# Hybrid attention layer with adaptive norm, three-branch and sliding-window mixers, gates

A Trainium2 kernel in Tile, and a series of changes to it. Each change is traced through the code, then its result is given.

The kernel normalises and modulates the input, splits it into high and low parts `hh` and `hl`, and runs four attention units: mixer B for two groups, then mixer A for two groups with branches "slc", "win" and "cmp". Each unit walks eight tiles of 128 queries; TensorE forms scores and weighted sums in PSUM, ScalarE and VectorE evacuate them, and `finish` leaves the heads for the DRAM blocks `o_dram`. In the units of mixer A, gate and merge projections run in between as `pieces`, which `pump` traces once `done[0]`, the column count divided by 2400, reaches their share of `whole[u]`. Working tiles come from pool `kq` by tag, with eight "q" slots, six "kt" slots and one "sp" slot. Recorded accesses to tiles, slot releases, and explicit edges made by `chain` and `after` order the engines and the DMAs.

## The inputs

The reference program's inputs, by name, type and shape:

~~~text
x: float32 [1, 1024, 1024]
c: float32 [1, 1024]
w_ada: float32 [1, 1024, 3072]
b_ada: float32 [1, 3072]
g_pre: float32 [1, 1024]
g_post: float32 [1, 1024]
w_in: float32 [1, 1024, 5144]
pe_cmp_k: float32 [1, 32, 64]
pe_cmp_v: float32 [1, 32, 64]
w_cmp_k1: float32 [1, 2048, 256]
w_cmp_k2: float32 [1, 256, 64]
w_cmp_v1: float32 [1, 2048, 256]
w_cmp_v2: float32 [1, 256, 64]
w_o_nsa: float32 [1, 512, 1024]
w_o_swa: float32 [1, 512, 1024]
w_out: float32 [1, 1024, 1024]
sinks: float32 [1, 8]
~~~

## The kernel

This version passes the check below. Parts that the changes do not touch are left out, as marked.

~~~python
from contextlib import ExitStack
import concourse.bass as bass
import concourse.tile as tile
from concourse import mybir
from concourse.masks import make_identity
F32 = mybir.dt.float32
F32R = mybir.dt.float32r
AF = mybir.ActivationFunctionType
ALU = mybir.AluOpType
PSUM = bass.MemoryType.PSUM
DRAM = bass.MemoryType.DRAM
P = 128
D = 1024
S = 1024
HS = 512
KC = D // P
NT = S // P
EPS = 1e-6
LATE = (0.5, 0.5)
LAG = 4
WARM = (7, 6, 3, 1, 1)
WBUFS = 6
AHEAD = 3
PRIO = 1500
BIGF = 3.0e38
OFF_QA, OFF_KC, OFF_VC, OFF_KS, OFF_VS, OFF_KW, OFF_VW = 0, 512, 640, 768, 896, 1024, 1152
OFF_GN, OFF_ZA, OFF_QB, OFF_KB, OFF_VB, OFF_ZB, OFF_MG = 1280, 1304, 1816, 2328, 2456, 2584, 3096
def w_blocks():
    names, cols = [], []
    def add(name, pieces):
        names.append(name)
        cols.append(pieces)
    add("KB", [(OFF_KB, 128)])
    add("KCR", [(OFF_KC, 128)])
# ... lines 35 to 42 left out
    for k in range(4):
        add(f"ZA{k}", [(OFF_ZA + k * 128, 128)])
    for k in range(4):
        add(f"ZB{k}", [(OFF_ZB + k * 128, 128)])
    for m in range(8):
        add(f"MA{m}", [(OFF_MG + m * 128, 128)])
        add(f"MB{m}", [(OFF_MG + 1024 + m * 128, 128)])
    return names, cols
W_NAMES, W_COLS = w_blocks()
PAIRS = [("ZA0", "ZA1"), ("ZA2", "ZA3")] + [(f"MA{2 * m}", f"MA{2 * m + 1}") for m in range(4)] + [(f"MB{m + 4}", f"MB{m}") for m in range(4)]
NP = len(PAIRS)
RAW = ((2, 3, 4, 5), (0, 1, 6, 7), (8, 9))
SUMS = ((0, 1), (2, 3), (4, 5, 6, 7), (8, 9))
NMID = 4
GATED = (((0, 4), (8, 8)), ((0, 8), (6, 8)))
LOOK = 3
W_IDX = {n: i for i, n in enumerate(W_NAMES)}
def hybrid_kernel(tc, io, out):
    nc = tc.nc
    es = ExitStack()
    main = es.enter_context(tc.tile_pool(name="main", bufs=1))
    wp = es.enter_context(tc.tile_pool(name="wp", bufs=2))
    sm = es.enter_context(tc.tile_pool(name="sm", bufs=1, side="right"))
    dram = es.enter_context(tc.tile_pool(name="dram", bufs=1, space=DRAM))
    ps = es.enter_context(tc.tile_pool(name="ps", bufs=1, space=PSUM))
    BANKS = {"s": 3, "pt": 2, "pv": 1, "pj": 2}
    def bank(tag):
        return ps.tile([P, 512], F32, tag=tag, name=f"b_{tag}", bufs=BANKS[tag])
    last = {}
    def chain(tag, ins):
        if tag in last and last[tag].ins.engine == ins.ins.engine:
            tc.add_manual_dep(
                ins.ins, last[tag].ins.name,
                mybir.DependencyInfo(mybir.DependencyClass.NoSync, mybir.DependencyReason.DATA), reason=tag)
        last[tag] = ins
    marks = []
    hold = [None]
    ended = []
    done = [0.0]
    owed = []
    def mark(ins, columns):
        for o in [o for o in owed if o[0] <= done[0]]:
            after(ins, o[1])
            owed.remove(o)
        marks.append((done[0], ins))
        done[0] += columns / 2400
    def held(at):
        return next((ins for d, ins in reversed(marks) if d <= at), marks[0][1])
    def after(ins, other):
        tc.add_manual_dep(
            ins.ins, other.ins.name,
            mybir.DependencyInfo(mybir.DependencyClass.NoSync, mybir.DependencyReason.DATA), reason="pace")
    cyc = [0]
    def anybank():
        order = ["s", "pt", "pj", "s", "pv", "pt", "s", "pj"]
        cyc[0] += 1
        return bank(order[cyc[0] % 8])
    main.tile([P, 96], F32, name="pad")
    ident = main.tile([P, P], F32, name="ident")
    make_identity(nc, ident)
    ones = main.tile([P, P], F32, name="ones")
    nc.vector.memset(ones, 1.0)
    neg1 = sm.tile([P, 1], F32, name="neg1")
    nc.vector.memset(neg1, -0.5)
    smalls = sm.tile([P, 64], F32, name="smalls")
# ... lines 108 to 110 left out
    nsink = sm.tile([P, 8], F32, name="nsink")
    nc.vector.tensor_scalar(nsink, smalls[:, 40:48], -1.0, None, ALU.mult)
    cvalid = smalls[:, 48:49]
    mod = sm.tile([P, 24], F32, name="mod")
    amod = sm.tile([P, 8], F32, name="amod")
    gates = sm.tile([P, NT, 3, 2, 4], F32, name="gates")
    hh = [[main.tile([P, HS], F32R, name=f"hh{k}", tag=f"hh{k}_{n}") for n in range(2)] for k in range(KC)]
    hl = [[main.tile([P, HS], F32R, name=f"hl{k}", tag=f"hl{k}_{n}") for n in range(2)] for k in range(KC)]
    o_dram = [dram.tile([P, S], F32, name=f"od{k}", tag=f"od{k}") for k in range(8)]
    KH = KC // 2
    s_dram = [{n: dram.tile([P, KH, P], F32, name=f"s{n}{p}", tag=f"s{n}{p}") for n in ("S1", "S2", "S3", "S4")}
              for p in range(NP)]
    x_dram, u_dram, e_dram = ([dram.tile([P, HS], F32, name=f"{n}d{p}", tag=f"{n}d{p}") for p in range(NP)]
                              for n in "xue")
    h_dram = [dram.tile([P, HS], F32, name=f"h1d{k}", tag=f"h1d{k}") for k in range(KC)]
    t_dram = {n: [dram.tile([P, HS], F32, name=f"{n}d{k}", tag=f"{n}d{k}") for k in range(KH)]
              for n in ("T1", "T2", "T3", "T4")}
    def quarter_of(name, j):
        return io["w_blk"][W_IDX[name]][:, KH * j : KH * j + KH, :]
    def raw_half(src, shape=(P, KH, P)):
        raw = wp.tile(shape, F32, name="wraw", tag="wraw", bufs=3)
        chain("wraw", nc.sync.dma_start(raw, src))
        return raw, shape
    cast_count = [0]
    def split_half(raw, shape, low=None):
        wh = wp.tile(shape, F32R, name="wh", tag="wh", bufs=WBUFS)
        wl = wp.tile(shape, F32R, name="wl", tag="wl", bufs=WBUFS)
        if low is None and hold[0] is None and not ended:
            cast_count[0] += 1
            if cast_count[0] < 3:
                after(ins := nc.vector.tensor_copy(wh, raw), last["dve"])
                last["cast"] = ins
            else:
# ... lines 144 to 152 left out
        return wh, wl
    def load_half(src, shape=(P, KH, P), low=None):
        return split_half(*raw_half(src, shape), low=low)
    def load_block_raw(name):
        src = io["w_blk"][W_IDX[name]]
        return [raw_half(src[:, KH * j : KH * j + KH, :]) for j in range(2)]
    def load_block(name, low=None):
        return [split_half(*raw, low=low) for raw in load_block_raw(name)]
# ... lines 161 to 178 left out
    vp = attn_es.enter_context(tc.tile_pool(name="vp", bufs=1))
    V = [vp.tile([P, 6, 2, 64], F32R, name=f"V{i}", tag=f"V{i}") for i in range(NT)]
    kc2 = vp.tile([P, 2, 2, 64], F32R, name="kc2")
# ... lines 182 to 188 left out
    def f_products(k, j, t, w):
        wh, wl = (x[:, j * P : j * P + P] for x in w)
        return [
            lambda: nc.tensor.matmul(t, lhsT=wh, rhs=hh[k][0], start=(k == 0), stop=False),
            lambda: nc.tensor.matmul(t, lhsT=wl, rhs=hh[k][0], start=False, stop=False),
            lambda: nc.tensor.matmul(t, lhsT=wh, rhs=hl[k][0], start=False, stop=(k == KC - 1))]
# ... lines 195 to 203 left out
    def dve(ins):
        chain("dve", ins)
        return ins
    def act(ins):
        chain("act", ins)
        return ins
# ... lines 210 to 217 left out
    def form_gates(half):
        ge = gates[:, 4 * half : 4 * half + 4].rearrange("p i b g r -> p (i b g r)")
        after(nc.scalar.activation(ge, ge, AF.Exp, scale=-1.0), last["act"])
# ... lines 221 to 230 left out
    vw_pool = vw_es.enter_context(tc.tile_pool(name="vw", bufs=1, side="right", reuse_waits="tile"))
    with tc.tile_pool(name="pro", bufs=1, reuse_waits="tile") as pro:
        def load(tile, src):
            chain("ld", nc.sync.dma_start(tile, src))
            return tile
        def new_wa():
            return pro.tile([P, D], F32, name="wa", tag="wa", bufs=4)
        def ada(blk, wa):
            dve(nc.vector.tensor_tensor_reduce(
                out=wa, in0=wa, in1=cb, scale=1.0, scalar=smalls[:, 8 + blk : 9 + blk],
                op0=ALU.mult, op1=ALU.add, accum_out=mod[:, blk : blk + 1]))
        def first_high(k, raw):
            wv = vw_pool.tile([P, 408], F32R, name="wvh", tag=f"wvh{k}")
            wf = wp.tile([P, 384], F32R, name="wh", tag="wh", bufs=WBUFS)
            act(nc.scalar.copy(wv, raw[:, :408]))
            chain("wh", act(nc.scalar.copy(wf, raw[:, 408:])))
            return wv, wf
        def first_low(k, raw, high):
            wv = vw_pool.tile([P, 408], F32R, name="wvl", tag=f"wvl{k}")
            wf = wp.tile([P, 384], F32R, name="wl", tag="wl", bufs=WBUFS)
# ... lines 251 to 254 left out
        def keep_warm(n):
            for _ in range(n):
                chain("kout", nc.tensor.matmul(spare[:, 128:256], lhsT=ones, rhs=ones, start=True, stop=True))
        def unit(xh, k, rstd):
            dve(nc.vector.scalar_tensor_tensor(xh, xh, g_pre[:, k : k + 1], rstd, ALU.mult, ALU.mult))
        def adapt_high(half, k, src, t):
            sc, sh = (amod if half == 0 else mod[:, 8:])[:, k : k + 1], mod[:, k : k + 1]
            act(nc.scalar.activation(hh[k][half], src, AF.Identity, bias=sh, scale=sc))
            act(nc.scalar.activation(t, src, AF.Identity, bias=sh, scale=sc))
        def adapt_low(half, k, t):
            dve(nc.vector.tensor_tensor(hl[k][half], t, hh[k][half].bitcast(F32), ALU.subtract))
        eps = sm.tile([P, 1], F32, name="eps")
        nc.vector.memset(eps, EPS)
        def row_scales(sums):
            ms = sm.tile([P, 4], F32, name="ms", tag="ms", bufs=2)
            act(nc.scalar.activation(ms, sums, AF.Sqrt, scale=1.0 / D, bias=eps))
            dve(nc.vector.reciprocal(ms, ms))
            dg = pro.tile([P, 4, P], F32, name="dgr", tag="dgr", bufs=1)
# ... lines 273 to 276 left out
        rows = [pro.tile([P, D], F32, name="xr", tag="xr", bufs=4) for _ in range(4)]
        raws = [pro.tile([P, 408 + 384], F32, name="wfr", tag="wfr", bufs=2) for _ in range(2)]
# ... lines 279 to 281 left out
        cb = pro.tile([P, D], F32, name="cb")
        def turn(k, tiles, t):
            for i in tiles:
                chain("kout", nc.tensor.transpose(t[:, i * P : i * P + P], rows[i][:, k * P : k * P + P], ident))
# ... lines 286 to 294 left out
        def load_first(k):
            raw = raws[k] if k < 2 else pro.tile([P, 408 + 384], F32, name="wfr", tag="wfr", bufs=2)
            return load(raw, io["w_first"][k])
        def loads(k):
            return load_ada(8 + k), load_ada(k), load_first(k)
        def condition(k, was):
            ada(8 + k, was[0])
            ada(k, was[1])
            modulate(k)
        def modulate(k):
            dve(nc.vector.tensor_tensor(amod[:, k : k + 1], mod[:, 8 + k : 9 + k], g_pre[:, k : k + 1], ALU.mult))
        with tc.high_priority():
            nc.scalar.dma_start(cb[0:1, :], io["c"].unsqueeze(0))
            act(nc.scalar.activation(sm.tile([P, 1], F32, name="root"), eps, AF.Sqrt))
# ... lines 309 to 321 left out
            for i in range(4):
                junk = pro.tile([P, D], F32, name="junk", tag="junk", bufs=1)
                ss = sm.tile([P, 1], F32, name="ssr", tag="ssr", bufs=4)
# ... lines 325 to 340 left out
            part = sm.tile([P, 1], F32, name="part")
# ... lines 342 to 349 left out
        ss1 = sm.tile([P, 4], F32, name="ss1")
        wh = first_high(0, ld[2])
        xs1 = []
        for k in range(KC):
            nxt = loads(k + 1) if k + 1 < KC else None
            t = pro.tile([P, HS], F32, name="ht", tag="ht", bufs=3)
# ... lines 356 to 384 left out
        for k in range(KC):
            xh = pro.tile([P, HS], F32, name="xh", tag="xh", bufs=8)
# ... lines 387 to 390 left out
        def square(i):
            act(nc.scalar.activation(xn[i], xn[i], AF.Square, accum_out=ss1[:, i : i + 1]))
        def split_v(j):
            lows = []
            wv.append(split_half(*raw_v[j], low=lows))
            lows[0]()
# ... lines 397 to 407 left out
        v_out(2, vb[2])
        sp = bank("s")
        tk = proj_half(wk, 0, lambda: bank("pv"))
        tv = proj_half(wv, 0, lambda: bank("pt"), lambda: nc.tensor.matmul(sp, lhsT=ones, rhs=dg, start=True, stop=True))
        rstd = pro.tile([P, HS], F32, name="rstd", tag="rstd", bufs=1)
        act(nc.scalar.copy(rstd, sp))
        for k in range(2):
            unit(xs1[k], k, rstd)
# ... lines 416 to 426 left out
    kq = attn_es.enter_context(tc.tile_pool(name="kq", bufs=1, reuse_waits="tile"))
    vc2 = kq.tile([P, 2, 2, 2, 64], F32R, name="vc2")
    Q = {}
    K = {}
    def q_block(mixer, g, p, half, w, t=None, act=lambda i: i, dve=lambda i: i):
        if t is None:
            t = proj_half(w, half, lambda: bank("pj"))
        for r in range(2):
            h = 4 * g + 2 * p + r
            qs = -(2.0 ** (h + 1)) / 8.0
            q = kq.tile([P, HS], F32R, name="q", tag="q", bufs=8)
# ... lines 438 to 442 left out
    def k_block(keys, half, w, t=None, act=lambda i: i, dve=lambda i: i):
        if t is None:
            t = proj_half(w, half, lambda: bank("pj"))
        for r in range(2):
            src = t[64 * r : 64 * r + 64, :]
            pre, tag, bufs = (P, "kts", 8) if keys[r][0] == "slc" or half else (0, "kt", 6)
            khp = kq.tile([P, pre + HS], F32R, name="kh", tag=tag, bufs=bufs)
            klp = kq.tile([P, pre + HS], F32R, name="kl", tag=tag, bufs=bufs)
            kh, kl = khp[:, pre:], klp[:, pre:]
            hi, lo = kh[64 * r : 64 * r + 64, :], kl[64 * r : 64 * r + 64, :]
            chain(tag, act(nc.scalar.copy(hi, src)))
            if pre and keys[r][0] != "slc":
                before = K[(keys[r], 0)]
                for to, was in zip((khp, klp), before):
                    after(nc.sync.dma_start(to[:, :P].bitcast(F32), was[:, HS - P :].bitcast(F32)), last["pj"])
            elif pre:
                nc.scalar.copy(khp[:, pre - 64 : pre], kc2[:, 0, keys[r][1], :].bitcast(F32))
# ... lines 460 to 465 left out
    def q_fills(mixer, g, half):
        return [lambda p=p: q_block(mixer, g, p, half, load_block(f"Q{mixer}{g}{p}")) for p in range(2)]
    def k_fills(mixer, g, half):
        if mixer == "B":
            return [lambda: k_block([("swa", 0), ("swa", 1)], half, load_block("KB"))]
        return [lambda: k_block([("slc", g), ("win", g)], half, load_block(f"KA{g}"))]
    z_count = [0]
    def z_out(name, half, t):
        if half == 0:
            spilled[name] = dram.tile([P, S], F32, name=f"sp_{name}", tag=f"sp_{name}")
        z_count[0] += 1
        if hold[0] is None and z_count[0] % 3:
            sp = kq.tile([P, HS], F32, name="sp", tag="kt", bufs=6)
        else:
            sp = kq.tile([P, HS], F32, name="sp", tag="sp", bufs=1)
        nc.scalar.activation(sp, t, AF.Tanh, scale=0.5)
        nc.vector.scalar_tensor_tensor(sp, sp, 1.0, t, ALU.add, ALU.mult)
        nc.sync.dma_start(spilled[name][:, half * HS : half * HS + HS], sp)
    def store(dst, tile):
        nc.sync.dma_start(dst, tile)
    def half_of(name, half):
        if name not in spilled:
            spilled[name] = dram.tile([P, S], F32, name=f"sp_{name}", tag=f"sp_{name}")
        return spilled[name][:, half * HS : half * HS + HS]
    def gate_heads(k, cols, z, o):
        src = o_dram[k][:, cols]
        nc.sync.dma_start(o, src)
        nc.gpsimd.tensor_tensor(o, o, z, ALU.mult)
        nc.sync.dma_start(src, o)
    def settle(name, half, tile, th=None):
        if name.startswith("Z"):
            if th is None:
                th = kq.tile([P, HS], F32, name="acc", tag="kt", bufs=6)
            nc.scalar.activation(th, tile, AF.Tanh, scale=0.5)
            nc.vector.scalar_tensor_tensor(tile, th, 1.0, tile, ALU.add, ALU.mult)
            if (name, half) in (("ZA1", 0), ("ZA1", 1), ("ZA3", 0)):
                gate_heads(int(name[2]), slice(half * HS, half * HS + HS), tile, th)
                return
        store(half_of(name, half), tile)
    def raw_ends(p):
        c = {}
        def keep(t):
            c["x"] = kq.tile([P, HS], F32, name="acc", tag="kt", bufs=6)
            nc.scalar.copy(c["x"], t)
            store(x_dram[p], c["x"])
        def whole_(t):
            if hold[0] is None and p % 2:
                sp = kq.tile([P, HS], F32, name="acc", tag="kt", bufs=6)
            else:
                sp = kq.tile([P, HS], F32, name="sp", tag="sp", bufs=1)
            nc.vector.tensor_tensor(sp, c["x"], t, ALU.add)
            settle(PAIRS[p][0], 0, sp, c["x"])
        return keep, whole_
    def raw_half_product(p, j, w, get, between=None):
        t = get()
        for kc in range(KH):
            hi, lo = hh[KH * j + kc][0], hl[KH * j + kc][0]
            ins = nc.tensor.matmul(t, lhsT=w[0][:, kc, :], rhs=hi, start=(kc == 0), stop=False)
            if kc == 0:
                chain("pj", ins)
                if hold[0] is not None:
                    after(ins, hold[0])
                if between:
                    between(ins)
# ... lines 530 to 532 left out
    def z_steps(names, pairs):
        def in_turn_with(ins):
            for earlier in ("mlp", "z"):
                if earlier in last:
                    after(ins, last[earlier])
        blocks = names + [PAIRS[p][0] for p in pairs]
        w = load_block(blocks[0])
        for n, name in enumerate(names):
            for half in range(2):
# ... lines 542 to 554 left out
                z_out(name, half, t)
                if half == 0 and n + 1 < len(blocks):
                    following = load_block(blocks[n + 1])
                yield ins
            w = following
        for n, p in enumerate(pairs):
# ... lines 561 to 568 left out
            w = following
    spilled = {}
    vb = [bank("s") for _ in range(3)]
    for k in range(KC):
# ... lines 573 to 587 left out
    def z_step():
        n = len(z_done)
        z_done.append(next(zs))
        for f in z_work.pop(n, []):
            after(f(), z_done[n])
    def at_mark(n, f):
        z_work.setdefault(n, []).append(f)
    def input_sums(k):
        t = {}
        def fetch(name, kk):
            t[name] = kq.tile([P, HS], F32R, name="q", tag="q", bufs=8).bitcast(F32)
            return nc.sync.dma_start(t[name], h_dram[kk])
        def whole(name, kk):
            t[name] = kq.tile([P, HS], F32R, name="q", tag="q", bufs=8).bitcast(F32)
            return nc.gpsimd.tensor_tensor(t[name], hh[kk][0].bitcast(F32), hl[kk][0].bitcast(F32), ALU.add)
        def form(to, x, y, op_):
            return nc.gpsimd.tensor_tensor(t[to], t[x], t[y], op_)
        def store(name, x):
            return nc.sync.dma_start(t_dram[name][k], t[x])
# ... lines 607 to 613 left out
    gate_part = sm.tile([P, 8], F32, name="gpart")
    gate_c = {}
    def gate_half(h):
        def get():
            gate_c["raw"] = kq.tile([P, HS], F32, name="cg", tag="kt", bufs=6)
            return nc.scalar.dma_start(gate_c["raw"], io["c"][h * HS : h * HS + HS].partition_broadcast(P))
        def place():
            gate_c[h] = bank(("pv", "s")[h])
            return nc.scalar.copy(gate_c[h], gate_c["raw"])
        at_mark(8 * h, get)
        at_mark(2 + 10 * h, place)
    with tc.tile_pool(name="c1", bufs=1, reuse_waits="tile") as c1:
        flats = []
        def gate_sums(n):
            h, j, row = n // 4, n % 4, []
            start = 1 + 5 * (n // 2) + 2 * (n % 2)
            def fetch():
                if n % 2:
                    row.append(c1.tile([P, 2, HS], F32, name="gr", tag="craw", bufs=2))
                else:
                    row.append(kq.tile([P, 2, HS], F32, name="gr", tag="DC"))
                src = io["w_adaT"][(16 + 2 * j) * P : (18 + 2 * j) * P, h * HS : h * HS + HS]
                return nc.scalar.dma_start(row[0], src.rearrange("(r p) t -> p r t", r=2))
            def sum_(r):
                blk, part, wa = 16 + 2 * j + r, gate_part[:, 2 * j + r : 2 * j + r + 1], row[0][:, r]
                return nc.vector.tensor_tensor_reduce(
                    out=wa, in0=wa, in1=gate_c[h], scale=1.0, scalar=part if h else smalls[:, 8 + blk : 9 + blk],
                    op0=ALU.mult, op1=ALU.add, accum_out=mod[:, blk : blk + 1] if h else part)
# ... lines 642 to 651 left out
        raws = [c1.tile([P, 16, 64], F32, name="craw", tag="craw", bufs=2) for _ in range(2)]
        def raw_out(raw, half, t):
            nc.scalar.copy(raw[:, :, 32 * half : 32 * half + 32], t.rearrange("p (b l) -> p l b", l=16))
# ... lines 655 to 658 left out
        def blocks_of(side):
            raw = raws[side]
            pe = sm.tile([P, 16], F32, name="pe", tag="pe", bufs=2)
            after(nc.scalar.dma_start(pe, io["peT"][side]), last["act"])
            flat = c1.tile([P, 16, P], F32, name="flat", tag="flat", bufs=1)
# ... lines 664 to 674 left out
        def split_flat(side, j):
            part = flats[side][:, 8 * j : 8 * j + 8]
            fh, fl = (c1.tile([P, 8, P], F32R, name=f"{x}{j}", tag=f"{x}{j}", bufs=1) for x in ("fh", "fl"))
            after(nc.scalar.copy(fh, part), z_done[-1])
            after(nc.vector.tensor_tensor(fl, part, fh.bitcast(F32), ALU.subtract), last["cast"])
            split_flats[side, j] = fh, fl
        def mlp(side):
# ... lines 682 to 687 left out
            for n in range(8):
                raw = c1.tile([P, HS], F32, name="w1raw", tag="w1raw", bufs=3)
                chain("w1raw", nc.scalar.dma_start(raw, io["w1"][side, n]))
                w1h, w1l = (kq.tile([P, P + HS], F32R, name="w1", tag="kts", bufs=8)[:, :HS] for _ in range(2))
# ... lines 692 to 710 left out
            he = c1.tile([P, 256], F32, name="he", tag="he", bufs=1)
# ... lines 712 to 716 left out
        def mlp_end(side, he):
# ... lines 718 to 721 left out
            h1T = c1.tile([P, 2, 126], F32, name="h1T", tag="h1T", bufs=1)
# ... lines 723 to 726 left out
            if side == 0:
                w2 = c1.tile([P, 2, P], F32, name="w2k", tag="w2")
# ... lines 729 to 733 left out
                kcf = c1.tile([P, 2, 64], F32, name="kcf", tag="cf", bufs=2)
# ... lines 735 to 738 left out
            else:
                w2 = c1.tile([P, 2, 64], F32, name="w2v", tag="w2")
# ... lines 741 to 747 left out
                for par in range(2):
                    vcf = c1.tile([P, 2, 64], F32, name="vcf", tag="cf", bufs=2)
# ... lines 750 to 771 left out
    def pair_sums(p, get):
        steps = [("S1", 3, 2, 3, ALU.add), ("S3", 2, 0, 2, ALU.subtract),
                 ("S2", 0, 3, 0, ALU.subtract), ("S4", 1, 1, 0, ALU.subtract)]
        quads = []
        def load(when):
            quads.extend(get(when))
        def step(name, to, x, y, op_, when):
            after(nc.gpsimd.tensor_tensor(quads[to], quads[x], quads[y], op_), held(when))
            nc.sync.dma_start(s_dram[p][name].rearrange("p k t -> p (k t)"), quads[to])
        return [load] + [lambda when, f=f: step(*f, when) for f in steps]
    nc.vector.tensor_tensor(amod, mod[:, 16:24], g_post, ALU.mult)
    DC = kq.tile([P, S], F32, name="DC", tag="DC")
    after(nc.scalar.dma_start(DC, io["DC"]), last["cast"])
    at = attn_es.enter_context(tc.tile_pool(name="at", bufs=1, reuse_waits="tile"))
    tables = {}
    def load_tables(mixer):
        tab = at.tile([P, HS + P], F32, name="tab", tag="tab", bufs=1)
# ... lines 789 to 802 left out
    def pump():
        while pieces and pieces[0][0] <= done[0]:
            at, f = pieces.pop(0)
            with tc.high_priority(offset=-PRIO):
                f(at)
    cmp_scores = {}
    pcs = []
    for n in range(4):
        pcs.append(at.tile([P, P], F32, name=f"pc{n}", tag=f"pc{n}"))
        nc.vector.memset(pcs[n], 0.0)
    pc_next = [0]
    def pc_pair():
        pc_next[0] += 1
        return pcs[pc_next[0] % 4]
    def scores(mixer, g, i, br):
        half, qo = i // 4, (i % 4) * P
        sums = sm.tile([P, 4], F32, name="sums", tag="sums", bufs=4)
        rr = sm.tile([P, 4], F32, name="rr", tag="rr", bufs=4)
# ... lines 821 to 824 left out
        else:
# ... lines 826 to 837 left out
            mins = sm.tile([P, 3, 4], F32, name="mins", tag="mins", bufs=4)
            last_min = mins[:, n - 1, :]
            rows = []
            if br == "slc":
                minc = sm.tile([P, 4], F32, name="minc", tag="minc", bufs=2)
# ... lines 843 to 847 left out
        for r in range(4):
            h = 4 * g + r
            pump()
            if len(rows) < 4:
                q = Q[(mixer, h, half)][:, qo : qo + P]
                if br != "swa" or r == 0:
                    row = whole_row = at.tile([P, width], F32, name=tag, tag=tag, bufs=4)
# ... lines 855 to 914 left out
    def weigh_pairs(g, pairs, pv):
# ... lines 916 to 922 left out
        ph = at.tile([P, 512], F32R, name="ph", tag="ph", bufs=2)[:, :256]
        pl = at.tile([P, 512], F32R, name="pl", tag="pl", bufs=2)[:, :256]
# ... lines 925 to 932 left out
    def weigh(mixer, g, i, br, tiles, pv, first, last):
# ... lines 934 to 939 left out
        for n, (off, v) in enumerate(todo):
# ... lines 941 to 948 left out
            ph = at.tile([P, 512], F32R, name="ph", tag="ph", bufs=2)
            pl = at.tile([P, 512], F32R, name="pl", tag="pl", bufs=2)
# ... lines 951 to 956 left out
    def finish(mixer, g, i, pv):
        if mixer == "B":
            end = g == 1 and i == NT - 1
            zt = at.tile([64, 512], F32, name="zb", tag="pw", bufs=4)
            ot = at.tile([64, 512], F32, name="ob", tag="zt" if end else "pw", bufs=1 if end else 4)
            zt = zt.rearrange("d (r t) -> d r t", r=4)
        else:
            zt = at.tile([64, 4, P], F32, name="zt", tag="zt", bufs=1)
            ot = at.tile([64, 512], F32, name="ot", tag="ot", bufs=1)
# ... lines 966 to 981 left out
        def __init__(self, src):
            self.src, self.w = src, None
        def load(self):
            if self.w is None:
                self.w = load_half(self.src)
            return self.w
    class Part:
        def __init__(self, weights, rhs, first=None, out=None, before=None):
            self.weights, self.rhs, self.first, self.out, self.before = weights, rhs, first, out, before
            self.stop = out is not None
            self.then = None
# ... lines 993 to 1022 left out
    def h_set(j, half):
        return lambda: [(hh[k][half], hl[k][half]) for k in range(KH * j, KH * j + KH)]
# ... lines 1025 to 1032 left out
    class Late:
        def __init__(self, p):
            self.p = p
        def whole(self):
            w = load_block(PAIRS[self.p][0])
            for j, end in enumerate(raw_ends(self.p)):
                end(raw_half_product(self.p, j, w[j], lambda: bank("pj"))[0])
    def plan_q(mixer, g, half):
        return sum((parts(f"Q{mixer}{g}{p}", [half], lambda name, half, t, p=p: q_block(mixer, g, p, half, None, t))
                    for p in range(2)), [])
    def plan_k(g, half):
        return parts(f"KA{g}", [half], lambda name, half, t: k_block([("slc", g), ("win", g)], half, None, t))
    sets = {}
    def set_load(name, j, half):
        sets[name] = res = []
        for k in range(KH):
            kk = KH * j + k
            pair = [main.tile([P, HS], F32R, name=f"{x}t{kk}", tag=f"{x}{kk}_{half}") for x in ("hh", "hl")]
            nc.sync.dma_start(pair[1].bitcast(F32), t_dram[name][k])
            res.append(pair)
    def set_form(name, ks):
        for k in ks:
            hi, lo = sets[name][k]
            after(nc.scalar.copy(hi, lo.bitcast(F32)), hold[0])
            nc.gpsimd.tensor_tensor(lo, lo.bitcast(F32), hi.bitcast(F32), ALU.subtract)
    def paced_form(name, k, at):
        hold[0] = held(at)
        set_form(name, (k,))
    def ahead_of(part, f):
        was = part.before
        def both():
            f()
            if was:
                was()
        part.before = both
    def t_set(name):
        return lambda: sets[name]
    def behind(part, f):
        part.then = f
# ... lines 1072 to 1079 left out
    def turned_products(p):
        a = PAIRS[p][0]
        c = {}
        def keep(t):
            c["y"] = kq.tile([P, HS], F32, name="acc", tag="kt", bufs=6)
            nc.scalar.copy(c["y"], t)
        def whole_(t):
            x = kq.tile([P, HS], F32, name="acc", tag="kt", bufs=6)
            nc.scalar.copy(x, t)
            store(x_dram[p], x)
            nc.gpsimd.tensor_tensor(c["y"], c["y"], x, ALU.add)
            store(half_of(a, 0), c["y"])
        return (Part(Weights(quarter_of(a, 0)), h_set(0, 0), None, whole_),
                Part(Weights(quarter_of(a, 1)), h_set(1, 0), None, keep))
    def fresh(src):
        t = kq.tile([P, HS], F32, name="acc", tag="kt", bufs=6)
        nc.sync.dma_start(t, src)
        return t
    def middle_products(p, apart=False):
        a = PAIRS[p][0]
        c = {}
        def get():
            c["u"] = fresh(x_dram[p])
        def out_u(t):
            nc.vector.tensor_tensor(c["u"], c["u"], t, ALU.add)
            store(u_dram[p], c["u"])
        def out_e(t):
            c["e"] = kq.tile([P, HS], F32, name="acc", tag="kt", bufs=6)
            nc.vector.tensor_tensor(c["e"], c["u"], t, ALU.add)
            store(e_dram[p], c["e"])
        def out_c(t):
            sp = kq.tile([P, HS], F32, name="sp", tag="sp", bufs=1)
            nc.vector.tensor_tensor(sp, c["e"], t, ALU.add)
            settle(a, 1, sp, c["e"])
        def again():
            c["u"] = fresh(u_dram[p])
        return [Part(Weights(s_dram[p]["S2"]), t_set("T2"), None, out_u, get),
                Part(Weights(s_dram[p]["S1"]), t_set("T1"), None, out_e, again if apart else None),
                Part(Weights(s_dram[p]["S4"]), h_set(1, 1), None, out_c)]
    def last_products(p):
        b = PAIRS[p][1]
        c = {}
        def get():
            c["e"], c["u"] = fresh(e_dram[p]), fresh(u_dram[p])
        def out_7(t):
            nc.vector.tensor_tensor(c["u"], c["u"], t, ALU.add)
            store(u_dram[p], c["u"])
            nc.vector.tensor_tensor(c["e"], c["e"], t, ALU.add)
            settle(b, 1, c["e"])
        def again():
            c["u"] = fresh(u_dram[p])
        def out_4(t):
            nc.vector.tensor_tensor(c["u"], c["u"], t, ALU.add)
            settle(b, 0, c["u"])
        return [Part(Weights(s_dram[p]["S3"]), t_set("T3"), None, out_7, get),
                Part(Weights(quarter_of(b, 1)), t_set("T4"), None, out_4, again)]
    def late_sums(p):
        def get(when):
            res = []
            for name in PAIRS[p]:
                t = at.tile([P, S], F32, name="ps", tag="ps", bufs=4)
                after(nc.sync.dma_start(t.rearrange("p (k t) -> p k t", k=KC), io["w_blk"][W_IDX[name]]), held(when))
                res += [t[:, :HS], t[:, HS:]]
            return res
        return pair_sums(p, get)
    def paced_sums(p):
        def get(when):
            a11, a12 = (kq.tile([P, HS], F32, name="sa", tag="kts", bufs=8) for _ in range(2))
            a21, a22 = (kq.tile([P, HS], F32, name="sb", tag="kt", bufs=6) for _ in range(2))
            for n, t in ((2, a21), (3, a22), (0, a11), (1, a12)):
                after(nc.sync.dma_start(t.rearrange("p (k t) -> p k t", k=KH), quarter_of(PAIRS[p][n // 2], n % 2)),
                      held(when))
            return a11, a12, a21, a22
        return pair_sums(p, get)
    late = [Late(p) for p in RAW[1]]
    n_late = len(late)
    late_done = [0]
    units = [("B", 0), ("B", 1), ("A", 0), ("A", 1)]
    whole = []
    for mixer, g in units:
        columns = 0
        for i in range(NT):
            for br in ["swa"] if mixer == "B" else ["slc", "win", "cmp"]:
                nb = {"swa": min(i, 1), "slc": i, "win": min(i, 4), "cmp": 0}[br] + 1
                columns += 1650 if br == "cmp" else 2048 * nb + 8 * (nb * P + 64 * (br == "slc"))
        whole.append(columns / 2400)
    for u, (mixer, g) in enumerate(units):
        if g == 0:
            load_tables(mixer)
        begun = done[0]
        brs = ["swa"] if mixer == "B" else ["slc", "win", "cmp"]
        tasks = [(i, br) for i in range(NT) for br in brs]
        nt = len(tasks)
        at_step = {}
        def spread(fs, lo, hi):
            for n, f in enumerate(fs):
                at_step.setdefault(int(lo + (hi - lo) * n / len(fs)), []).append(f)
        if mixer == "B":
            own = [] if u == 1 else k_fills(mixer, g, 1)
# ... lines 1179 to 1182 left out
            for n, p in enumerate(SUMS[u]):
                for f, share in zip(late_sums(p), (0.12, 0.3, 0.35, 0.4, 0.45)):
                    pieces.append((begun + whole[u] * (share + 0.42 * n), f))
            pieces.sort(key=lambda x: x[0])
        else:
            if u == 2:
                line = raw_products(RAW[2][:1]) + plan_k(g, 1) + plan_q("A", g, 1)
                q0, q1 = (parts(f"QA1{p}", [0], lambda name, half, t, p=p: q_block("A", 1, p, half, None, t), (1, 0))
                          for p in range(2))
                k1 = parts("KA1", [0], lambda name, half, t: k_block([("slc", 1), ("win", 1)], half, None, t), (1, 0))
                z0, z1 = turned_products(RAW[2][1])
                line += q0 + [z1, q1[0], k1[0], q1[1], k1[1], z0]
                behind(k1[0], lambda: set_load("T2", 1, 0))
# ... lines 1196 to 1199 left out
                for name, first in (("T2", at0 - 1.2), ("T1", at0 + 2)):
                    for k in range(KH):
                        pieces.append((begun + whole[u] * (first + 0.3 * k) / len(line),
                                       lambda at, name=name, k=k: paced_form(name, k, at)))
                for n, p in enumerate(SUMS[u]):
                    for f, share in zip(paced_sums(p), (0.0, 0.05, 0.07, 0.09, 0.11)):
                        pieces.append((begun + whole[u] * (share + 0.085 * n + 0.1), f))
            else:
                line = plan_k(g, 1) + plan_q("A", g, 1)
# ... lines 1209 to 1215 left out
                for n, p in enumerate(SUMS[u]):
                    for f, share in zip(paced_sums(p), (0.0, 0.05, 0.07, 0.09, 0.11)):
                        pieces.append((begun + whole[u] * (share + 0.12 * n + 0.16), f))
                at4 = len(line)
                line += [f[0] for f in e[2:]] + [f[1] for f in e]
                for name, first in (("T3", 8.5), ("T4", at4 + 2.6)):
                    for k in range(KH):
                        pieces.append((begun + whole[u] * (first + 0.35 * k) / len(line),
                                       lambda at, name=name, k=k: paced_form(name, k, at)))
                def earlier_heads(k, cols):
                    def f(at):
                        n = cols.stop - cols.start
                        z, o = (kq.tile([P, HS], F32, name="acc", tag="kt", bufs=6)[:, :n] for _ in range(2))
                        after(nc.sync.dma_start(z, spilled[f"ZA{k}"][:, cols]), held(at))
                        gate_heads(k, cols, z, o)
                    return f
                pieces.append((begun + whole[u] * 0.52, earlier_heads(0, slice(HS, S))))
                pieces.append((begun + whole[u] * 0.67, earlier_heads(3, slice(HS, HS + 256))))
# ... lines 1234 to 1237 left out
            for n, f in enumerate(line):
                ahead = line[n : n + 1 + LOOK]
                for k in range(2):
                    pieces.append((begun + whole[u] * (n + k / 2) / len(line),
                                   lambda at, f=f, k=k, ahead=ahead: f.piece(k, at, ahead)))
            pieces.sort(key=lambda x: x[0])
        prev = None
        pvs = {}
# ... lines 1246 to 1252 left out
        for n, (i, br) in enumerate(tasks):
# ... lines 1254 to 1261 left out
            prev = (i, br, tiles)
            hold[0] = held(done[0] - AHEAD)
            for f in at_step.get(n, []):
                f()
            now = done[0] - begun
            while mixer == "B":
                part = ((late_done[0] + 0.5) / n_late - sum(LATE[:u])) / LATE[u]
                if part > 1 or part * whole[u] > now:
                    break
                hold[0] = held(begun + part * whole[u] - AHEAD)
                late.pop(0).whole()
                late_done[0] += 1
        with tc.high_priority(offset=PRIO):
            second(prev)
        for at, f in pieces:
            f(at)
        pieces.clear()
    hold[0] = None
    ended.append(True)
    attn_es.close()
    with tc.tile_pool(name="ot", bufs=1, reuse_waits="tile") as op:
        oh, ol = {}, {}
        def tmp(tag, bufs=2):
            return op.tile([P, HS], F32, name=tag, tag=tag, bufs=bufs)
        def heads_out(k):
            oh[k] = op.tile([P, S], F32R, name=f"oh{k}", tag=f"oh{k}")
            ol[k] = op.tile([P, S], F32R, name=f"ol{k}", tag=f"ol{k}")
            for half in range(2):
                sl = slice(half * HS, half * HS + HS)
                od = tmp("t1", 3)
                nc.sync.dma_start(od, o_dram[k][:, sl])
                nc.scalar.copy(oh[k][:, sl], od)
                nc.vector.tensor_tensor(ol[k][:, sl], od, oh[k][:, sl].bitcast(F32), ALU.subtract)
        for k in range(4, 8):
            heads_out(k)
        def merge_gate(name, half, dst):
            nc.sync.dma_start(dst, spilled[name][:, half * HS : half * HS + HS])
            nc.scalar.activation(dst, dst, AF.Sigmoid)
        def seam_part(w, rhs):
# ... lines 1301 to 1310 left out
        for n, p in enumerate(range(NP - 4, NP)):
            b = PAIRS[p][1]
            if n < 2:
                both_ = op.tile([P, S], F32, name="sgm", tag=f"ol{3 - n}")
                e, y = both_[:, :HS], both_[:, HS:]
            else:
                e, y = tmp("t2", 4), tmp("t2", 4)
            nc.sync.dma_start(e, e_dram[p])
            nc.sync.dma_start(y, u_dram[p])
            t = seam_part(load_half(s_dram[p]["S3"]), sets["T3"])
# ... lines 1321 to 1348 left out
        ya = [op.tile([P, 4, S], F32, name=f"ym{j}", tag=f"ym{j}") for j in range(2)]
        W = {}
        def w_set(name, k, src, places):
            a, b = places
            W[name, k] = a, b
            return nc.scalar.copy(a, src), nc.gpsimd.tensor_tensor(b, src, a.bitcast(F32), ALU.subtract)
        def w_rows(k):
            rs = [op.tile([P, HS], F32, name="r", tag="r", bufs=7) for _ in range(2)]
            for n in range(2):
                nc.sync.dma_start(rs[n], io["w_out"][k * P : (k + 1) * P, n * HS : n * HS + HS])
            return rs
        def of_h(s, k):
            j, n = (4 * s + k) // 2, (4 * s + k) % 2
            return [main.tile([P, HS], F32R, name=f"{x}w{j}", tag=f"{x}{j}_{n}") for x in ("hh", "hl")]
        def of_heads(tag):
            t = op.tile([P, 2, HS], F32R, name="wt", tag=tag)
            return t[:, 0, :], t[:, 1, :]
# ... lines 1366 to 1398 left out
        def last_set():
            for k in range(4):
                raw = wp.tile([P, HS], F32, name="wraw", tag="wraw", bufs=3)
                nc.sync.dma_start(raw, io["w_out"][(k + 4) * P : (k + 5) * P, lo_])
                for ins, tag in zip(w_set("B21", k, raw, of_heads(f"oh{k}")), ("high", "pool")):
                    after(ins, last[tag])
# ... lines 1405 to 1413 left out
        def split_rows(src, eng):
            a = wp.tile([P, 4, P], F32R, name="wh", tag="wh", bufs=WBUFS)
            b = wp.tile([P, 4, P], F32R, name="wl", tag="wl", bufs=WBUFS)
# ... lines 1417 to 1420 left out
        def row_set(p, name):
            down, up = slice(p * P, p * P + P), slice(HS + p * P, HS + p * P + P)
            A = {"A11": ya[0][:, :, up], "A12": ya[1][:, :, up], "A21": ya[0][:, :, down], "A22": ya[1][:, :, down]}
            A.update({n: sums[p, n] for n in ("S1", "S2") if (p, n) in sums})
            def form(name, x, y, op_):
                s = sums[p, name] = op.tile([P, 4, P], F32, name="t2", tag="t2", bufs=4)
                nc.vector.tensor_tensor(s, A[x], A[y], op_)
                A[name] = s
# ... lines 1429 to 1436 left out
            return split_rows(A[name], nc.vector if name in ("S1", "S4") or p == 0 and name in ("S2", "A22") else nc.gpsimd)
        def product(t, a, name, cols=slice(0, HS)):
            for k in range(4):
                bh, bl = (w[:, cols] for w in W[name, k])
# ... lines 1441 to 1447 left out
        def rows_part(i, j, n, y):
            ns = slice(n * HS, n * HS + HS)
            if j == 0:
                ss = sm.tile([P, 2], F32, name="ss", tag="ss", bufs=4)
# ... lines 1452 to 1462 left out
            rs = sm.tile([P, 1], F32, name="rs", tag="rs", bufs=2)
# ... lines 1464 to 1469 left out
        ends = sm.tile([P, 2], F32, name="ends")
# ... lines 1471 to 1480 left out
        def last_out(i, z):
            ss, done_ = begun_rows[i]
            rs = sm.tile([P, 1], F32, name="rs", tag="rs", bufs=2)
# ... lines 1484 to 1488 left out
        STEPS = [("A11", "B11"), ("S3", "T3"), ("S1", "T1"), ("S2", "T2"), ("A22", "T4"), ("S4", "B22"), ("A12", "B21")]
# ... lines 1490 to 1494 left out
        def sets_to(k):
            while at_set[0] < min(k, len(todo)):
                p, n = todo[at_set[0]][:2]
                ready[p, n] = row_set(p, n)
                at_set[0] += 1
        for m in range(8):
            y = ya[m // 4][:, m % 4, :]
            def emit(sl, ty, sg):
                nc.vector.tensor_tensor(sg, ty, sg, ALU.mult)
                nc.vector.tensor_tensor(y[:, sl], y[:, sl], sg, ALU.add)
# ... lines 1505 to 1510 left out
        ggb = op.tile([P, D], F32, name="ggb", tag="ol0")
        ca = [op.tile([P, 2, HS], F32, name="cx", tag=f"ol{n}") for n in range(1, 4)]
# ... lines 1513 to 1519 left out
        for step, (p, n, wn) in enumerate(todo):
            sets_to(step + 3)
            X, Y, V, Z = spare[p % 2]
# ... lines 1523 to 1536 left out
            elif p == 3 and n == "S2":
                G = tmp("t2", 4)
# ... lines 1539 to 1572 left out
def kernel(**inputs):
# ... lines 1574 to 1587 left out
    def percol(v):
        return v.reshape(-1, P).T
# ... lines 1590 to 1597 left out
    def dist(d, bad):
        return np.where(bad, np.float32(1e30), d.astype(np.float32)).astype(np.float32)
    j = np.arange(S)[None, :]
    d = p + 896 - j
    DC = dist(d, d < 0)
    j = np.arange(HS)[None, :]
    d = 512 + p - j
    DW = dist(d, (d < 0) | (d >= 512))
    j = np.arange(256)[None, :]
    d = 128 + p - j
    DB = dist(d, (d < 0) | (d >= 128))
    d = p - 16 * (np.arange(120)[None, :] - 56) - 31
    DCMP = dist(d, d < 0)
    def lay_w1(w):
        return w.reshape(2, 8, 2, 64, 256).transpose(1, 0, 3, 2, 4).reshape(8, P, HS)
    def lay_pe(w):
        return w.reshape(2, 16, 64).transpose(0, 2, 1).reshape(P, 16)
    def lay_wo(w):
        return w.reshape(4, P, 8, P).transpose(2, 1, 0, 3)
# ... lines 1617 to 1635 left out
    io = {k[3:]: nc.dram_tensor(k, v.shape, mybir.dt.from_np(v.dtype), kind="ExternalInput").ap()
          for k, v in arrays.items()}
    out = nc.dram_tensor("out_0", (S, D), F32, kind="ExternalOutput").ap()
# ... lines 1639 to 1643 left out
~~~

## The check

Each version is built for the chip and then run in the instruction-level simulator with its race detector on. The run must end, and the outputs must be finite and agree with the reference within bounds. A version can fail by a data race (a PSUM bank conflict among them), a semaphore race, a deadlock, NaN or inf, wrong values, a read of memory that it has not written, or a refusal by the build. The simulator fills memory that was never written with NaN and refuses most reads of bytes that still belong to an earlier tile. Tile gives a tile its slot at its first write; tiles of one tag take their slots in the order in which the code first writes them, while other ready work may be reordered; a deadlock over slots is found when the kernel is built.

## Change 1, to the kernel above

This one passes the check and is taken as given; a later change starts from it.

~~~diff
--- before.py
+++ after.py
@@ -54,6 +54,7 @@
 RAW = ((2, 3, 4, 5), (0, 1, 6, 7), (8, 9))
 SUMS = ((0, 1), (2, 3), (4, 5, 6, 7), (8, 9))
 NMID = 4
+AT_ONCE = (("ZA1", 0), ("ZA1", 1), ("ZA3", 0))
 GATED = (((0, 4), (8, 8)), ((0, 8), (6, 8)))
 LOOK = 3
 W_IDX = {n: i for i, n in enumerate(W_NAMES)}
@@ -487,19 +488,24 @@
         if name not in spilled:
             spilled[name] = dram.tile([P, S], F32, name=f"sp_{name}", tag=f"sp_{name}")
         return spilled[name][:, half * HS : half * HS + HS]
+    def of_queries(src):
+        t = kq.tile([P, HS], F32R, name="hd", tag="q", bufs=8).bitcast(F32)[:, : src.shape[-1]]
+        nc.sync.dma_start(t, src)
+        return t
+    def heads_of(name, half):
+        if (name, half) in AT_ONCE:
+            return of_queries(o_dram[int(name[2])][:, half * HS : half * HS + HS])
     def gate_heads(k, cols, z, o):
-        src = o_dram[k][:, cols]
-        nc.sync.dma_start(o, src)
         nc.gpsimd.tensor_tensor(o, o, z, ALU.mult)
-        nc.sync.dma_start(src, o)
-    def settle(name, half, tile, th=None):
+        nc.sync.dma_start(o_dram[k][:, cols], o)
+    def settle(name, half, tile, th=None, heads=None):
         if name.startswith("Z"):
             if th is None:
                 th = kq.tile([P, HS], F32, name="acc", tag="kt", bufs=6)
             nc.scalar.activation(th, tile, AF.Tanh, scale=0.5)
             nc.vector.scalar_tensor_tensor(tile, th, 1.0, tile, ALU.add, ALU.mult)
-            if (name, half) in (("ZA1", 0), ("ZA1", 1), ("ZA3", 0)):
-                gate_heads(int(name[2]), slice(half * HS, half * HS + HS), tile, th)
+            if heads is not None:
+                gate_heads(int(name[2]), slice(half * HS, half * HS + HS), tile, heads)
                 return
         store(half_of(name, half), tile)
     def raw_ends(p):
@@ -509,10 +515,7 @@
             nc.scalar.copy(c["x"], t)
             store(x_dram[p], c["x"])
         def whole_(t):
-            if hold[0] is None and p % 2:
-                sp = kq.tile([P, HS], F32, name="acc", tag="kt", bufs=6)
-            else:
-                sp = kq.tile([P, HS], F32, name="sp", tag="sp", bufs=1)
+            sp = c["x"] if hold[0] is None else kq.tile([P, HS], F32, name="sp", tag="sp", bufs=1)
             nc.vector.tensor_tensor(sp, c["x"], t, ALU.add)
             settle(PAIRS[p][0], 0, sp, c["x"])
         return keep, whole_
@@ -1120,17 +1123,17 @@
         b = PAIRS[p][1]
         c = {}
         def get():
-            c["e"], c["u"] = fresh(e_dram[p]), fresh(u_dram[p])
+            c["e"], c["u"], c["o"] = fresh(e_dram[p]), fresh(u_dram[p]), heads_of(b, 1)
         def out_7(t):
             nc.vector.tensor_tensor(c["u"], c["u"], t, ALU.add)
             store(u_dram[p], c["u"])
             nc.vector.tensor_tensor(c["e"], c["e"], t, ALU.add)
-            settle(b, 1, c["e"])
+            settle(b, 1, c["e"], None, c["o"])
         def again():
-            c["u"] = fresh(u_dram[p])
+            c["u"], c["o"] = fresh(u_dram[p]), heads_of(b, 0)
         def out_4(t):
             nc.vector.tensor_tensor(c["u"], c["u"], t, ALU.add)
-            settle(b, 0, c["u"])
+            settle(b, 0, c["u"], None, c["o"])
         return [Part(Weights(s_dram[p]["S3"]), t_set("T3"), None, out_7, get),
                 Part(Weights(quarter_of(b, 1)), t_set("T4"), None, out_4, again)]
     def late_sums(p):
@@ -1222,15 +1225,14 @@
                     for k in range(KH):
                         pieces.append((begun + whole[u] * (first + 0.35 * k) / len(line),
                                        lambda at, name=name, k=k: paced_form(name, k, at)))
-                def earlier_heads(k, cols):
-                    def f(at):
-                        n = cols.stop - cols.start
-                        z, o = (kq.tile([P, HS], F32, name="acc", tag="kt", bufs=6)[:, :n] for _ in range(2))
-                        after(nc.sync.dma_start(z, spilled[f"ZA{k}"][:, cols]), held(at))
-                        gate_heads(k, cols, z, o)
-                    return f
-                pieces.append((begun + whole[u] * 0.52, earlier_heads(0, slice(HS, S))))
-                pieces.append((begun + whole[u] * 0.67, earlier_heads(3, slice(HS, HS + 256))))
+                def earlier_heads(k, cols, when):
+                    got = []
+                    def read(at):
+                        got.extend(of_queries(src[:, cols]) for src in (spilled[f"ZA{k}"], o_dram[k]))
+                    pieces.append((begun + whole[u] * (when - 0.05), read))
+                    pieces.append((begun + whole[u] * when, lambda at: gate_heads(k, cols, *got)))
+                earlier_heads(0, slice(HS, S), 0.55)
+                earlier_heads(3, slice(HS, HS + 256), 0.75)
             for n, f in enumerate(line[1:]):
                 if f.before:
                     ahead_of(line[n], f.before)
~~~

## Change 2, to the kernel above

~~~diff
--- before.py
+++ after.py
@@ -505,7 +505,10 @@
     def raw_ends(p):
         c = {}
         def keep(t):
-            c["x"] = kq.tile([P, HS], F32, name="acc", tag="kt", bufs=6)
+            if hold[0] is None and p == RAW[0][0]:
+                c["x"] = kq.tile([P, HS], F32, name="sp", tag="sp", bufs=1)
+            else:
+                c["x"] = kq.tile([P, HS], F32, name="acc", tag="kt", bufs=6)
             nc.scalar.copy(c["x"], t)
             store(x_dram[p], c["x"])
         def whole_(t):
~~~

The change makes `keep` take its tile `c["x"]` from tag "sp" instead of "kt" for the first pair of `RAW[0]` while `hold[0]` is None. Two things are to be checked: whether the "sp" slot is free by the time `whole_` for that pair writes its own tile, and whether the `z_out` tiles of tag "sp" are released before `keep` writes `c["x"]`.

`RAW[0][0]` is 2, and `PAIRS[2]` is ("MA0", "MA1"). In `keep`, `nc.scalar.copy(c["x"], t)` becomes the first write of a tile of tag "sp", which has `bufs=1`. In `whole_`, `p % 2` is 0 for this pair, so the else branch asks for a second tile of tag "sp". That tile's first write is `nc.vector.tensor_tensor(sp, c["x"], t, ALU.add)`, which also reads `c["x"]`.

The circle closes on this one instruction. The add waits for the "sp" slot; the only slot is held by `c["x"]`; `c["x"]` is released after all its accessors; the add is one of them. Two tiles must live at once in one slot.

`z_out` takes "sp" on every third call. Its activation, vector operation and store are traced in the first loop of `z_steps`, ahead of the pairs, so those tiles drain and `keep` obtains the slot. The stall is therefore met in `whole_`, and later tiles, such as those of `set_load` that wait for old readers of `hl`, never get their slots.

Verdict: it deadlocks.

Result: the version deadlocked.

~~~text
DeadlockException: Deadlock detected!
Tile hlt0_6618 (needed by I-6619, InstDMACopy from kernel.py::1054) is waiting for a slot of tag 'hl0_1' of pool 'main' (bufs=1); all of that tag's slots are held by hl0_103.
Tile hlt0_5107 (needed by I-5108, InstDMACopy from kernel.py::1054) is waiting for a slot of tag 'hl0_0' of pool 'main' (bufs=1); all of that tag's slots are held by hl0_102.
Tile hlt4_4810 (needed by I-4811, InstDMACopy from kernel.py::1054) is waiting for a slot of tag 'hl4_0' of pool 'main' (bufs=1); all of that tag's slots are held by hl4_110.
Tile hlt4_8082 (needed by I-8083, InstDMACopy from kernel.py::1054) is waiting for a slot of tag 'hl4_1' of pool 'main' (bufs=1); all of that tag's slots are held by hl4_111.
[cut]
~~~

## Change 3, on top of change 1

~~~diff
--- before.py
+++ after.py
@@ -511,7 +511,10 @@
     def raw_ends(p):
         c = {}
         def keep(t):
-            c["x"] = kq.tile([P, HS], F32, name="acc", tag="kt", bufs=6)
+            if hold[0] is None and p == RAW[0][0]:
+                c["x"] = kq.tile([P, HS], F32, name="sp", tag="sp", bufs=1)
+            else:
+                c["x"] = kq.tile([P, HS], F32, name="acc", tag="kt", bufs=6)
             nc.scalar.copy(c["x"], t)
             store(x_dram[p], c["x"])
         def whole_(t):
~~~

The change places `c["x"]` of the first pair of `RAW[0]` in the single "sp" slot instead of "kt" while `hold[0]` is None. Two things are to be checked: whether `whole_` for that pair needs no second "sp" tile while `c["x"]` is live, and whether the slot passes between `z_out` and `keep` without either waiting on later work.

`RAW[0][0]` is 2. `keep` writes `c["x"]` into the "sp" slot and stores it to `x_dram[2]`. In the version it starts from, `whole_` has `sp = c["x"]` when `hold[0]` is None, so `nc.vector.tensor_tensor(sp, c["x"], t, ALU.add)` works in place and asks for no tile. The recorded read by the store makes the add wait for it. `settle` receives "MA0", which does not begin with "Z", so only `store(half_of(name, half), tile)` follows. One tile occupies the one slot.

`z_out` uses "sp" on every third call: an activation, a vector operation and a store. The loop over `names` in `z_steps` stands before the loop over `pairs`, so these tiles have all their accessors in front of `keep` and need nothing from it. The release of `c["x"]` needs the copy, two stores and the add; the add needs pair 2's second product, which uses weights and a PSUM bank but no "sp" tile. Pairs 3, 4 and 5 keep `c["x"]` in "kt" and add in place. The slot passes forward only.

Verdict: it passes the check.

Result: the version passed the check.

## Change 4, on top of change 3

~~~diff
--- before.py
+++ after.py
@@ -1131,12 +1131,12 @@
             nc.vector.tensor_tensor(c["u"], c["u"], t, ALU.add)
             store(u_dram[p], c["u"])
             nc.vector.tensor_tensor(c["e"], c["e"], t, ALU.add)
-            settle(b, 1, c["e"], None, c["o"])
+            settle(b, 1, c["e"])
         def again():
-            c["u"], c["o"] = fresh(u_dram[p]), heads_of(b, 0)
+            c["u"] = fresh(u_dram[p])
         def out_4(t):
             nc.vector.tensor_tensor(c["u"], c["u"], t, ALU.add)
-            settle(b, 0, c["u"], None, c["o"])
+            settle(b, 0, c["u"])
         return [Part(Weights(s_dram[p]["S3"]), t_set("T3"), None, out_7, get),
                 Part(Weights(quarter_of(b, 1)), t_set("T4"), None, out_4, again)]
     def late_sums(p):
~~~

The change stops `out_7` and `out_4` from passing `c["o"]` to `settle` and drops the `heads_of` read in `again`, keeping the one in `get`. Two things are to be checked: whether the columns of `o_dram` listed in `AT_ONCE` are still multiplied by their gates before `heads_out` uses them, and whether the "q" slot of the remaining `c["o"]` is released without a reader.

In the version it starts from, `settle` reaches `gate_heads` only under `if heads is not None`. The calls in `out_7` and `out_4` now leave `heads` at None, and those in `whole_` and `out_c` never pass it. The halves ("ZA1", 0), ("ZA1", 1) and ("ZA3", 0) therefore fall through to `store(half_of(name, half), tile)`: the gate goes to `spilled`, and `o_dram` is untouched. The remaining `gate_heads` calls cover columns 512:1024 of block 0 and 512:768 of block 3. `GATED` lists tile ranges (0, 4), (8, 8), (0, 8) and (6, 8) for blocks 0 to 3. Nothing covers block 1 or columns 0:512 of block 3, and `heads_out` only loads and splits what `o_dram` holds.

The read kept in `get` fills a "q" tile through one DMA and has no other accessor, so its slot is released when that DMA completes; this place holds. The loss is in the data: 1,536 of mixer A's 4,096 block columns enter the output projection without their gate, finite but wrong.

Verdict: it gives wrong values.

Result: the version gave wrong values.

~~~text
output 0 (1, 1024, 1024): relative error 2.014e-01 (under 2e-2 is asked for); farthest at (0, 212, 171): -2.3809814453125 for 0.664294958114624
~~~

## Change 5, on top of change 3

~~~diff
--- before.py
+++ after.py
@@ -518,7 +518,10 @@
             nc.scalar.copy(c["x"], t)
             store(x_dram[p], c["x"])
         def whole_(t):
-            sp = c["x"] if hold[0] is None else kq.tile([P, HS], F32, name="sp", tag="sp", bufs=1)
+            if hold[0] is None and p % 2:
+                sp = kq.tile([P, HS], F32, name="acc", tag="kt", bufs=6)
+            else:
+                sp = kq.tile([P, HS], F32, name="sp", tag="sp", bufs=1)
             nc.vector.tensor_tensor(sp, c["x"], t, ALU.add)
             settle(PAIRS[p][0], 0, sp, c["x"])
         return keep, whole_
~~~

The change makes `whole_` write its sum to a separate tile again, of tag "kt" for odd `p` with `hold[0]` None and otherwise of tag "sp". Two things are to be checked: whether the "kt" tiles for odd pairs find a slot among the six, and whether the "sp" tile for the first pair of `RAW[0]` can get its slot while `c["x"]` is still to be read.

`RAW[0]` is (2, 3, 4, 5), so the odd pairs are 3 and 5. For each, `keep` takes one "kt" tile and `whole_` takes another, two of six slots. The first is released after its store to `x_dram[p]` and the add; the second after `store(half_of(name, half), tile)`. The first release needs no "kt" slot beyond the second tile's, and the second release needs none, so these slots turn over.

For `p` = 2 the version it starts from has `keep` put `c["x"]` into tag "sp", `bufs=1`, since `p == RAW[0][0]` and `hold[0]` is None. Here `p % 2` is 0, so `whole_` goes to the else branch and asks for another tile of tag "sp". Its first write is `nc.vector.tensor_tensor(sp, c["x"], t, ALU.add)`. That add cannot start without the slot; the slot belongs to `c["x"]`; `c["x"]` is released only when every accessor has run; and the add itself reads `c["x"]`. One slot is asked to hold two tiles in the same instruction, so the add and the work that needs it wait for ever.

Verdict: it deadlocks.

Result: the version deadlocked.

~~~text
DeadlockException: Deadlock detected!
Tile hlt0_6618 (needed by I-6619, InstDMACopy from kernel.py::1060) is waiting for a slot of tag 'hl0_1' of pool 'main' (bufs=1); all of that tag's slots are held by hl0_103.
Tile hlt0_5107 (needed by I-5108, InstDMACopy from kernel.py::1060) is waiting for a slot of tag 'hl0_0' of pool 'main' (bufs=1); all of that tag's slots are held by hl0_102.
Tile hlt4_4810 (needed by I-4811, InstDMACopy from kernel.py::1060) is waiting for a slot of tag 'hl4_0' of pool 'main' (bufs=1); all of that tag's slots are held by hl4_110.
Tile hlt4_8081 (needed by I-8082, InstDMACopy from kernel.py::1060) is waiting for a slot of tag 'hl4_1' of pool 'main' (bufs=1); all of that tag's slots are held by hl4_111.
[cut]
~~~

## Change 6, on top of change 3

~~~diff
--- before.py
+++ after.py
@@ -504,8 +504,8 @@
                 th = kq.tile([P, HS], F32, name="acc", tag="kt", bufs=6)
             nc.scalar.activation(th, tile, AF.Tanh, scale=0.5)
             nc.vector.scalar_tensor_tensor(tile, th, 1.0, tile, ALU.add, ALU.mult)
-            if heads is not None:
-                gate_heads(int(name[2]), slice(half * HS, half * HS + HS), tile, heads)
+            if (name, half) in (("ZA1", 0), ("ZA1", 1), ("ZA3", 0)):
+                gate_heads(int(name[2]), slice(half * HS, half * HS + HS), tile, th)
                 return
         store(half_of(name, half), tile)
     def raw_ends(p):
@@ -1235,7 +1235,7 @@
                     pieces.append((begun + whole[u] * (when - 0.05), read))
                     pieces.append((begun + whole[u] * when, lambda at: gate_heads(k, cols, *got)))
                 earlier_heads(0, slice(HS, S), 0.55)
-                earlier_heads(3, slice(HS, HS + 256), 0.75)
+                earlier_heads(3, slice(HS, HS + 256), 0.69)
             for n, f in enumerate(line[1:]):
                 if f.before:
                     ahead_of(line[n], f.before)
~~~

The change makes `settle` choose the gated halves by name and hand `th` to `gate_heads`, and moves the second `earlier_heads` from 0.75 to 0.69. Two things are to be checked: whether the earlier read of `o_dram[3]` follows the writes of its columns, and whether `th` holds the attention heads of that half when `gate_heads` multiplies it.

Unit 3 has 220,048 columns by the formula for `whole`; tiles 0 to 5 take 138,924. `earlier_heads(3, slice(HS, HS + 256), 0.69)` reads columns 512:768 of `o_dram[3]`, tiles 4 and 5, at share 0.64, or 140,831. `finish` for tile 5 needs all three branches, and the closing `second(prev)` shows that weighing runs one task late, so it follows the scores of (6, "slc"), 8 * (7 * 128 + 64) = 7,680 columns. `scores` calls `pump()` before each head; before the fourth, 5,760 of these count. Even with all 1,650 of (5, "cmp") outstanding, `done[0]` has reached 143,034 columns. The read is traced before columns 640:768 are written: half of its 256 columns are unwritten, NaN in the simulator.

`th` holds the Tanh result, and `gate_heads` no longer loads `o`, so three halves become gate times tanh instead of gate times heads. That second fault gives finite numbers which only the final comparison meets; the NaN is met first, when `nc.sync.dma_start(t, src)` reads `o_dram[3]`.

Verdict: it produces NaN or inf.

Result: the version produced NaN or inf.

~~~text
NonfiniteError: od3_121 has 16384 nan elements, 50%
~~~

## Change 7, to the kernel above

~~~diff
--- before.py
+++ after.py
@@ -509,10 +509,7 @@
             nc.scalar.copy(c["x"], t)
             store(x_dram[p], c["x"])
         def whole_(t):
-            if hold[0] is None and p % 2:
-                sp = kq.tile([P, HS], F32, name="acc", tag="kt", bufs=6)
-            else:
-                sp = kq.tile([P, HS], F32, name="sp", tag="sp", bufs=1)
+            sp = c["x"] if hold[0] is None else kq.tile([P, HS], F32, name="sp", tag="sp", bufs=1)
             nc.vector.tensor_tensor(sp, c["x"], t, ALU.add)
             settle(PAIRS[p][0], 0, sp, c["x"])
         return keep, whole_
~~~

The change makes `whole_` add into `c["x"]` itself when `hold[0]` is None, instead of into a new tile of tag "kt" or "sp". Two things are to be checked: whether the store to `x_dram[p]` reads `c["x"]` before the sum overwrites it, and whether no name beginning with "Z" reaches `settle` with `tile` and `th` the same buffer.

`keep` fills `c["x"]` with `nc.scalar.copy`, and `store(x_dram[p], c["x"])` issues a DMA that reads it. `whole_` is traced later and writes the same tile with `nc.vector.tensor_tensor(sp, c["x"], t, ALU.add)`. This is a write after a recorded read, so the add waits for the store's completion; the Trainium skill's page "DMA: Bandwidth & Descriptors" says that only the full count of 16 shows a transfer has landed. `x_dram[p]` keeps the first half product. The add reads and writes the same elements in place, and its sum goes out through `settle`.

`hold[0]` starts as None, becomes an instruction through `held` inside the units, and returns to None only after them. `RAW[0]` is (2, 3, 4, 5), with first names "MA0", "MA2", "MA4" and "MA6". "ZA0" and "ZA2" are pairs 0 and 1 of `RAW[1]`; `late.pop(0).whole()` runs them after `hold[0] = held(begun + part * whole[u] - AHEAD)`, so they still take a separate "sp" tile. The Tanh in `settle` never overwrites its own input.

Verdict: it passes the check.

Result: the version passed the check.
